# A change to a kernel

A Trainium2 kernel in raw Bass. Each change is traced through the code before it is run; then its result is given, and at the end why.

## The inputs

From the reference program:

~~~python
D_MODEL = 1024
BATCH = 1
SEQ = 512
DEPTH = 1
D_MIX = D_MODEL
D_ATTN = D_MIX // 2
D_CONV = D_MIX - D_ATTN
N_HEADS = 8
HEAD_DIM = D_ATTN // N_HEADS
CONV_WIDTH = 3
MOBA_BLOCK = 256
MOBA_TOPK = 3
Q_CHUNK = 64
ROPE_THETA = 10000.0
EPS = 1e-6
NEG = -1e30
kernel_name = "hymba_moba_shortconv_adaln_block"
_drawn_inputs = setup_inputs
def setup_inputs(seed: int = 0) -> dict:
    key = jax.random.key(seed)
    ks = jax.random.split(key, 13)
    d_in_cols = 4 * D_ATTN + 4 * D_CONV
    x = jax.random.normal(ks[0], (BATCH, SEQ, D_MODEL), jnp.float32)
    c = jax.random.normal(ks[1], (BATCH, D_MODEL), jnp.float32)
    offsets = jax.random.randint(ks[2], (BATCH, 1), 0, 1024, dtype=jnp.int32)
    positions = jnp.arange(SEQ, dtype=jnp.int32)[None, :] + offsets
    w_ada = jax.random.normal(ks[3], (D_MODEL, 3 * D_MODEL), jnp.float32) * (0.5 * D_MODEL ** -0.5)
    b_ada = 0.01 * jax.random.normal(ks[4], (3 * D_MODEL,), jnp.float32)
    g_norm = 1.0 + 0.02 * jax.random.normal(ks[5], (D_MODEL,), jnp.float32)
    w_in = jax.random.normal(ks[6], (D_MODEL, d_in_cols), jnp.float32) * D_MODEL ** -0.5
    w_conv = jax.random.normal(ks[7], (CONV_WIDTH, D_CONV), jnp.float32) * CONV_WIDTH ** -0.5
    g_attn_out = 1.0 + 0.02 * jax.random.normal(ks[8], (D_ATTN,), jnp.float32)
    g_conv_out = 1.0 + 0.02 * jax.random.normal(ks[9], (D_CONV,), jnp.float32)
    w_out = jax.random.normal(ks[10], (D_MIX, D_MODEL), jnp.float32) * D_MIX ** -0.5
    g_final = 1.0 + 0.02 * jax.random.normal(ks[11], (D_MODEL,), jnp.float32)
    return {"x": x, "c": c, "positions": positions, "w_ada": w_ada, "b_ada": b_ada,
            "g_norm": g_norm, "w_in": w_in, "w_conv": w_conv, "g_attn_out": g_attn_out,
            "g_conv_out": g_conv_out, "w_out": w_out, "g_final": g_final}
def setup_inputs(seed=0):
    import zlib
    import numpy as np
    out = dict(_drawn_inputs(seed))
    spreads = {}
    factors = {'b_ada': 6.272, 'g_norm': 7.543, 'g_attn_out': 8.0, 'g_conv_out': 8.0, 'g_final': 2.824}
    for name, (base, spread) in spreads.items():
        noise = np.random.default_rng([zlib.crc32(name.encode()), seed]).standard_normal(out[name].shape)
        drawn = base * np.exp(spread * noise) if base else spread * noise
        out[name] = __import__('jax').numpy.asarray(drawn.astype(out[name].dtype))
    for name, factor in factors.items():
        out[name] = (out[name] * factor).astype(out[name].dtype)
    return out
~~~

## The kernel

This version passes the check below. Parts that the changes do not touch are left out, as marked.

~~~python
import concourse.bass as bass
from concourse import mybir
from contextlib import ExitStack
F32 = mybir.dt.float32
F32R = mybir.dt.float32r
I32 = mybir.dt.int32
ALU = mybir.AluOpType
ACT = mybir.ActivationFunctionType
P = 128
BANK = 512
HD = 64
TAPS = 3
EPS = 1e-6
# ... lines 14 to 18 left out
C_B, C_GN, C_GA, C_GC, C_WC, C_SIGN, C_INVF, N_PRM = 0, 24, 32, 36, 40, 52, 64, 96
# ... lines 20 to 22 left out
NU = len(UNITS)
W_CONV0, W_ATTN0, NSLOT = NU, NU + 4, NU + 8
# ... lines 25 to 34 left out
def build(nc, x, c, pos, prm_d, ada_d, whead_d, wslots_d, gfin_d, out):
    S, D = x.shape
    KT, TT, NP = D // P, S // P, 4
    assert S == BANK and KT == 8 and TT == 4 and D == 2 * BANK
    NADA = KT + 4
    S_AT = {3: 0, 2: 512, 0: 896, 1: 1024}
    T_AT = {0: 0, 1: 512, 3: 896, 2: 1024}
    S_ORDER = [2, 0, 3, 1]
    TRI = 1280
    SB, TB = [2 * BANK, 5 * BANK], 5 * BANK
    V_BANK = [3, 4, 5, 6]
# ... lines 46 to 51 stand in the diff
            return nc.alloc_sbuf_tensor_at(name, [P, *shape], dt, offset=offset)
        def room(size):
            offset = cursor[0]
            cursor[0] = (offset + size + 31) // 32 * 32
            return offset
        def sb(name, shape, dt=F32):
            size = 4
            for n in shape:
                size *= n
            return at(name, room(size), shape, dt)
        def sem(name):
            return ctx.enter_context(nc.semaphore(name))
        base = cursor[0]
        h_hi = sb("h_hi", [KT, S], F32R)
        h_lo = sb("h_lo", [KT, S], F32R)
        wa_hi = at("wa_hi", base, [4, D], F32R)
        wa_lo = at("wa_lo", base + 16384, [4, D], F32R)
        base = room(6 * 8192)
        w_hi = [at(f"w_hi{i}", base + 8192 * i, [D], F32R) for i in range(6)]
        w_lo = [at(f"w_lo{i}", base + 8192 * i + 4096, [D], F32R) for i in range(6)]
        raw = [sb(f"raw{i}", [D]) for i in range(3)]
        base = cursor[0]
        cos_t, sin_t = sb("cos_t", [S]), sb("sin_t", [S])
        m1, m2 = sb("m1", [S]), sb("m2", [S])
        rq, rk = sb("rq", [S]), sb("rk", [S])
        qd = sb("qd", [2, S], F32R)
        x2 = at("x2", base, [TT, D])
        ang, turns = at("ang", base + 4096, [TT, 32]), at("turns", base + 4096 + 512, [TT, 32])
        posf = at("posf", base + 4096 + 1024, [TT])
        sin_k, cos_k = at("sin_k", base + 8192, [TT, P]), at("cos_k", base + 10240, [TT, P])
        qt = sb("qt", [2, S], F32R)
        base = cursor[0]
        kd = sb("kd", [2, S], F32R)
        om = at("om", base, [2, BANK])
# ... lines 86 to 92 stand in the diff
        xt = at("xt", base, [TT, D])
        ya_hi, ya_lo = at("ya_hi", base, [NP, S], F32R), at("ya_lo", base + 8192, [NP, S], F32R)
        probs = [sb(f"probs{h}", [TRI]) for h in range(2)]
        pt_hi, pt_lo = sb("pt_hi", [TRI], F32R), sb("pt_lo", [TRI], F32R)
        cz, zc, yc = sb("cz", [S]), sb("zc", [S]), sb("yc", [S])
        u = sb("u", [S + TAPS - 1])
        base = cursor[0]
        yc_hi, yc_lo = sb("yc_hi", [NP, S], F32R), sb("yc_lo", [NP, S], F32R)
        yc_raw, ya_raw = sb("yc_raw", [NP, S]), sb("ya_raw", [NP, S])
        ada = [at(f"ada{i}", base + 8192 * i, [2, D]) for i in range(4)]
        base = cursor[0]
        ytmp, za = sb("ytmp", [S]), sb("za", [S])
        crow = at("crow", base, [D])
        sq = sb("sq", [2, S])
        base = cursor[0]
        sqsum = sb("sqsum", [2, S])
        x_junk = at("x_junk", base, [D])
        mask = sb("mask", [S])
        ident, ones = sb("ident", [P]), sb("ones", [P])
        base = cursor[0]
        gate = sb("gate", [D])
        mod_junk = at("mod_junk", base, [D])
        base = cursor[0]
        gfin = sb("gfin", [D])
        c_bc = at("c_bc", base, [D])
        prm = sb("prm", [N_PRM])
        posi = sb("posi", [TT], I32)
        gs, sh, b1 = sb("gs", [KT]), sb("sh", [KT]), sb("b1", [KT])
        gcol = sb("gcol", [KT])
        ssx, ssx_e, rstd = sb("ssx", [TT]), sb("ssx_e", [TT]), sb("rstd", [TT])
        nhalf = sb("nhalf", [8])
        rmin, psums, prec = sb("rmin", [8]), sb("psums", [8]), sb("prec", [8])
        ssy, rsy = sb("ssy", [2, TT]), sb("rsy", [2, TT])
        ss2, fin_e, fin = sb("ss2", [16]), sb("fin_e", [TT]), sb("fin", [TT])
        assert cursor[0] <= nc.sbuf_usable_end, (cursor[0], nc.sbuf_usable_end)
        ps = ctx.enter_context(nc.psum_tensor("ps", [P, 8 * BANK], F32))
        def bank(b, lo=0, hi=BANK, p0=0, p1=P):
            return ps[p0:p1, b * BANK + lo:b * BANK + hi]
        c_in, pos_in, prm_in, gfin_in = sem("c_in"), sem("pos_in"), sem("prm_in"), sem("gfin_in")
        x_in = [sem(f"x_in{m}") for m in range(TT)]
        a0_in = [sem(f"a0_in{i}") for i in range(2)]
        ada_in = [sem(f"ada_in{i}") for i in range(4)]
        raw_in = [sem(f"raw_in{i}") for i in range(3)]
        x2_in, out_done = [sem(f"x2_in{m}") for m in range(TT)], sem("out_done")
        out_left = sem("out_left")
        pool_step, ident_ok, mask_ok, ones_ok, u0_ok = (sem("pool_step"), sem("ident_ok"), sem("mask_ok"),
                                                        sem("ones_ok"), sem("u0_ok"))
        c_silu, cb_out, cb_ok = sem("c_silu"), sem("cb_out"), sem("cb_ok")
        x_sq, x_rstd, x_norm, x_norm3, x_tr = sem("x_sq"), sem("x_rstd"), sem("x_norm"), sem("x_norm3"), sem("x_tr")
        angle, trig_k, trig_tr, trig_ok = sem("angle"), sem("trig_k"), sem("trig_tr"), sem("trig_ok")
        mod_step, b1_ok = sem("mod_step"), sem("b1_ok")
        h_ok, hhi_ok, hlo_ok = sem("h_ok"), sem("hhi_ok"), sem("hlo_ok")
        hw_hi0, hw_hi, hw_lo, chunk_done, head_out = sem("hw_hi0"), sem("hw_hi"), sem("hw_lo"), sem("chunk_done"), sem("head_out")
        s_hi, s_lo, unit_out = sem("s_hi"), sem("s_lo"), sem("unit_out")
        v_hi, v_lo = sem("v_hi"), sem("v_lo")
        rope_m, rope_r, q_split, k_split, qk_lo = (sem("rope_m"), sem("rope_r"), sem("q_split"), sem("k_split"),
                                                   sem("qk_lo"))
        dup_q, dup_k = sem("dup_q"), sem("dup_k")
        scores, row_min, exps, rec_ok, p_norm = sem("scores"), sem("row_min"), sem("exps"), sem("rec_ok"), sem("p_norm")
        p_tr, p_hi, p_lo, pv_out = sem("p_tr"), sem("p_hi"), sem("p_lo"), sem("pv_out")
        y_tmp, y_attn, za_ok, ya_gated = sem("y_tmp"), sem("y_attn"), sem("za_ok"), sem("ya_gated")
        c_copy, u_ok, tap_ok, y_conv = sem("c_copy"), sem("u_ok"), sem("tap_ok"), sem("y_conv")
        zc_ok, yc_gated = sem("zc_ok"), sem("yc_gated")
# ... lines 156 to 166 stand in the diff
            return raw[r % 3], raw_in[r % 3], 16 * (r // 3 + 1)
        def slot_place(n):
            if n >= W_ATTN0:
                return wa_hi[:, n - W_ATTN0, :], wa_lo[:, n - W_ATTN0, :]
# ... lines 171 to 177 left out
        def ada_place(j):
            i = j % 4 if j < KT else j % 2
            before = [jj for jj in range(1, j) if (jj % 4 if jj < KT else jj % 2) == i]
            return ada[i], ada_in[i], 16 * (len(before) + 1)
        def group(g):
            return (yc_raw, yc_hi, yc_lo) if g == 0 else (ya_raw, ya_hi, ya_lo)
# ... lines 184 to 187 left out
        def _(sp):
            def load_raw(r, src, wide):
# ... lines 190 to 192 left out
                elif r >= KT + 3:
                    sp.wait_ge(s_lo, r - KT - 2)
                sp.dma_start(dst[:, 0:wide], src).then_inc(arrived, 16)
            def load_ada(j):
                dst, arrived, _ = ada_place(j)
                if j >= 4:
                    sp.wait_ge(mod_step, 2 * ((j - 4 if j < 10 else j - 2) + 1))
# ... lines 200 to 202 left out
            sp.dma_start(prm[:, :], prm_d).then_inc(prm_in, 16)
# ... lines 204 to 253 left out
        def _(act):
# ... lines 255 to 262 left out
            def head_w(j):
                src, arrived, count = raw_place(j)
# ... lines 265 to 267 left out
                nc.scalar.activation(w_hi[j % 4][:, 0:HEAD_W], src[:, 0:HEAD_W], ACT.Copy).then_inc(hw_hi, 1)
            def slot(n):
                src, arrived, count = raw_place(KT + n)
                act.wait_ge(arrived, count)
                if 2 <= n < 5:
                    act.wait_ge(chunk_done, n + 3)
                elif n == 5:
                    act.wait_ge(head_out, 7)
                elif n >= W_ATTN0:
                    act.wait_ge(unit_out, NU)
                elif n >= 6:
                    act.wait_ge(unit_out, n - 5)
                nc.scalar.activation(slot_place(n)[0], src[:, :], ACT.Copy).then_inc(s_hi, 1)
# ... lines 281 to 284 left out
            for src, dst in ((ang, sin_k), (turns, cos_k)):
                nc.scalar.activation(dst[:, :, :].rearrange("p m (r f) -> p m r f", r=4),
                                     src[:, :, :].unsqueeze(2).broadcast_to([P, TT, 4, 32]), ACT.Sin).then_inc(trig_k, 1)
            square_x(3)
            act.wait_ge(x_rstd, TT)
            nc.scalar.activation(xt[:, TT - 1, :], xt[:, TT - 1, :], ACT.Copy, scale=rstd[:, TT - 1:TT]).then_inc(x_norm3, 1)
            act.wait_ge(trig_tr, 1)
            nc.scalar.activation(sin_t[:, :], bank(2), ACT.Copy, scale=prm[:, C_SIGN:C_SIGN + 1]).then_inc(trig_ok, 1)
            for j in range(KT):
                if j:
                    head_w(j)
                act.wait_ge(mod_step, 2 * j + 2)
                act.wait_ge(x_tr, j + 1)
                if j >= 2:
                    act.wait_ge(hlo_ok, j - 1)
                nc.scalar.activation(h_hi[:, j], bank(0), ACT.Identity, scale=gs[:, j:j + 1],
                                     bias=sh[:, j:j + 1]).then_inc(hhi_ok, 1)
                if j == 0:
                    nc.scalar.activation(cos_t[:, :], bank(3), ACT.Copy).then_inc(trig_ok, 1)
                nc.scalar.activation(h32[:, j % 2], bank(0), ACT.Identity, scale=gs[:, j:j + 1],
                                     bias=sh[:, j:j + 1]).then_inc(h_ok, 1)
                if j >= KT - 2:
                    slot(j - (KT - 2))
            def q_high(p):
                act.wait_ge(rope_r, 2 * p + 1)
                act.wait_ge(dup_q, 64 * p)
                nc.scalar.activation(qt[:, 0], rq[:, :], ACT.Copy, scale=-(HD ** -0.5)).then_inc(q_split, 1)
            def k_high(p):
                act.wait_ge(rope_r, 2 * p + 2)
                act.wait_ge(dup_k, 64 * p)
                nc.scalar.activation(kt[:, 0], rk[:, :], ACT.Copy).then_inc(k_split, 1)
            def value_high(m):
                act.wait_ge(head_out, 3 + m)
                nc.scalar.activation(v2[:, m, :, 0:HD], bank(V_BANK[m]).rearrange("p (h d) -> p h d", d=HD),
                                     ACT.Copy).then_inc(v_hi, 1)
            def copy_c(p):
# ... lines 321 to 325 left out
                nc.scalar.activation(cz[:, :], bank(7 if p == 0 else U[f"C{p}"] % 2), ACT.Copy).then_inc(c_copy, 1)
            def silu(name):
                n, p = U[name], int(name[2])
                to, ok, used = (zc, zc_ok, yc_gated) if name[1] == "C" else (za, za_ok, ya_gated)
                act.wait_ge(unit_out, n + 1)
                act.wait_ge(used, p)
                nc.scalar.activation(to[:, :], bank(n % 2), ACT.Silu).then_inc(ok, 1)
            def exponents(p, h):
                for n, i in enumerate(S_ORDER):
                    e = 4 * h + n
                    a, w = S_AT[i], P * (i + 1)
                    act.wait_ge(row_min, 8 * p + e + 1)
                    nc.scalar.activation(probs[h][:, a:a + w], probs[h][:, a:a + w], ACT.Exp, scale=-1.0,
                                         bias=rmin[:, e:e + 1], accum_out=psums[:, e:e + 1]).then_inc(exps, 1)
            def probs_high(p, h):
                act.wait_ge(p_tr, 2 * p + h + 1)
                act.wait_ge(pv_out, 2 * p + h)
                nc.scalar.activation(pt_hi[:, :], ps[:, TB:TB + TRI], ACT.Copy).then_inc(p_hi, 1)
            def other_half(p, h):
                act.wait_ge(pv_out, 2 * p + h + 1)
                act.wait_ge(y_attn, 2 * p)
                src = bank(2, p0=64, p1=128) if h == 0 else bank(3, p0=0, p1=64)
                nc.scalar.activation(ytmp[64 * h:64 * h + 64, :], src, ACT.Copy).then_inc(y_tmp, 1)
            def square_y(g, p):
                if g == 0:
                    act.wait_ge(y_conv, p + 1)
                    src = yc[:, :]
                else:
                    act.wait_ge(y_attn, 2 * p + 2)
                    src = ya_raw[:, p]
# ... lines 356 to 370 stand in the diff
            q_high(0)
            k_high(0)
            value_high(2)
            value_high(3)
# ... lines 375 to 421 left out
            probs_high(2, 0)
            slot(19)
            other_half(2, 0)
            probs_high(2, 1)
# ... lines 426 to 444 stand in the diff
            slot(27)
# ... lines 446 to 464 stand in the diff
                                     accum_out=ss2[:, e:e + 1]).then_inc(x2_sq, 1)
            def scale_left(m):
                act.wait_ge(fin_rs, m + 1)
                if m < TT - 1:
                    act.wait_ge(x2_g, m + 1)
                else:
                    act.wait_ge(x2_left, 1)
                nc.scalar.activation(x2[:, m, 0:BANK], x2[:, m, 0:BANK], ACT.Copy,
                                     scale=fin[:, m:m + 1]).then_inc(fin_left, 1)
            for e in range(len(PIECES) - 1):
# ... lines 475 to 480 left out
            nc.scalar.dma_start(out[m * P:(m + 1) * P, 0:BANK], x2[:, m, 0:BANK]).then_inc(out_left, 16)
        @block.gpsimd
        def _(pool):
            nc.gpsimd.memset(ident[:, :], 0.0).then_inc(pool_step, 1)
# ... lines 485 to 490 left out
            nc.gpsimd.affine_select(out=mask[:, S - P:S], in_=mask[:, S - P:S], compare_op=ALU.is_ge, fill=MASKED,
                                    base=0, pattern=[[-1, P]], channel_multiplier=1).then_inc(mask_ok, 1)
            for m in range(TT):
                pool.wait_ge(x_sq, m + 1)
                nc.gpsimd.tensor_scalar(ssx_e[:, m:m + 1], ssx[:, m:m + 1], EPS, None, ALU.add).then_inc(pool_step, 1)
# ... lines 496 to 498 left out
            def slot(n):
                src = raw_place(KT + n)[0]
                hi, lo = slot_place(n)
                pool.wait_ge(s_hi, n + 1)
                nc.gpsimd.tensor_tensor(lo, src[:, :], hi.bitcast(F32), ALU.subtract).then_inc(s_lo, 1)
            def add_square(g, p):
                pool.wait_ge(sq_ok[g], p + 1)
                if p >= 2:
                    pool.wait_ge(sq_add[g], p - 1)
                nc.gpsimd.tensor_tensor(sqsum[:, g], sqsum[:, g], sq[:, g], ALU.add).then_inc(sq_add[g], 1)
# ... lines 509 to 520 stand in the diff
            add_square(0, 1)
            slot(12)
            slot(13)
# ... lines 524 to 527 left out
            slot(17)
            add_square(0, 2)
            slot(18)
# ... lines 531 to 552 stand in the diff
                    if m == 0:
                        pool.wait_ge(gfin_in, 16)
                    nc.gpsimd.tensor_tensor(x2[:, m, 0:BANK], x2[:, m, 0:BANK], gfin[:, 0:BANK], ALU.mult
                                            ).then_inc(x2_g, 1)
# ... lines 557 to 560 left out
        def _(dve):
            nc.vector.memset(ones[:, :], 1.0).then_inc(ones_ok, 1)
            nc.vector.memset(u[:, 0:TAPS - 1], 0.0).then_inc(u0_ok, 1)
            steps = [0]
            def step(ins):
                ins.then_inc(angle, 1)
                steps[0] += 1
                dve.wait_ge(angle, steps[0])
            dve.wait_ge(pos_in, 16)
            dve.wait_ge(prm_in, 16)
            nc.vector.scalar_tensor_tensor(out=b1[:, :], in0=prm[:, C_B + KT:C_B + 2 * KT], scalar=1.0,
                                           in1=prm[:, C_GN:C_GN + KT], op0=ALU.add, op1=ALU.mult).then_inc(b1_ok, 1)
            nc.vector.tensor_copy(posf[:, :], posi[:, :]).then_inc(b1_ok, 1)
            dve.wait_ge(b1_ok, 2)
            for m in range(TT):
                ins = nc.vector.tensor_scalar(ang[:, m, :], prm[:, C_INVF:C_INVF + 32], posf[:, m:m + 1], None, ALU.mult)
            step(ins)
            step(nc.vector.tensor_scalar(turns[:, :, :], ang[:, :, :], TWO_PI_INV, ROUND, ALU.mult, ALU.add))
            step(nc.vector.tensor_scalar(turns[:, :, :], turns[:, :, :], ROUND, None, ALU.subtract))
            for piece in pieces:
                step(nc.vector.scalar_tensor_tensor(out=ang[:, :, :], in0=turns[:, :, :], scalar=-piece,
                                                    in1=ang[:, :, :], op0=ALU.mult, op1=ALU.add))
            step(nc.vector.tensor_scalar(ang[:, :, :], ang[:, :, :], PI_BELOW, -PI_BELOW, ALU.min, ALU.max))
            step(nc.vector.scalar_tensor_tensor(out=turns[:, :, :], in0=ang[:, :, :], scalar=-1.0,
                                                in1=ang[:, :, :], op0=ALU.mult, op1=ALU.min))
            nc.vector.tensor_scalar(turns[:, :, :], turns[:, :, :], PI / 2, None, ALU.add).then_inc(angle, 1)
            def mod_half(j, two):
                if j == 0:
                    src = ada[0]
                    dve.wait_ge(a0_in[two], 16)
                else:
                    src, arrived, count = ada_place(j)
                    dve.wait_ge(arrived, count)
                if j == 0:
                    dve.wait_ge(cb_out, 2)
                if j == 1 and two == 0:
                    dve.wait_ge(cb_ok, 2)
                if j or two:
                    dve.wait_ge(mod_step, 2 * j + two)
                c_rows = c_bc[:, :] if j else ps[:, 4 * BANK:6 * BANK]
                if j < KT and two == 0:
                    to, factor, first = gs[:, j:j + 1], prm[:, C_GN + j:C_GN + j + 1], b1[:, j:j + 1]
                elif j < KT:
                    to, factor, first = sh[:, j:j + 1], 1.0, prm[:, C_B + j:C_B + j + 1]
                else:
                    at = 2 * (j - KT) + two
                    to, factor, first = gcol[:, at:at + 1], 1.0, prm[:, C_B + 2 * KT + at:C_B + 2 * KT + at + 1]
                dve.tensor_tensor_reduce(mod_junk[:, :], src[:, two, :], c_rows, factor, first, ALU.mult, ALU.add,
                                         to).then_inc(mod_step, 1)
            def scale_x(m):
                dve.wait_ge(x_rstd, m + 1)
                nc.vector.tensor_scalar(xt[:, m, :], xt[:, m, :], rstd[:, m:m + 1], None, ALU.mult).then_inc(x_norm, 1)
            scale_x(0)
            scale_x(1)
            scale_x(2)
            mod_half(0, 0)
            mod_half(0, 1)
            src, arrived, count = raw_place(0)
            dve.wait_ge(arrived, count)
            nc.vector.tensor_copy(w_hi[0][:, 0:HEAD_W], src[:, 0:HEAD_W]).then_inc(hw_hi0, 1)
            for i in range(2):
                nc.vector.tensor_copy(c_bc[:, i * BANK:(i + 1) * BANK], bank(4 + i)).then_inc(cb_ok, 1)
            for j in range(KT):
                if j:
                    for two in range(2):
                        mod_half(j, two)
                dve.wait_ge(hw_hi if j else hw_hi0, j if j else 1)
                nc.vector.tensor_tensor(w_lo[j % 4][:, 0:HEAD_W], raw_place(j)[0][:, 0:HEAD_W],
                                        w_hi[j % 4][:, 0:HEAD_W].bitcast(F32), ALU.subtract).then_inc(hw_lo, 1)
                dve.wait_ge(hhi_ok, j + 1)
                dve.wait_ge(h_ok, j + 1)
                nc.vector.tensor_tensor(h_lo[:, j], h32[:, j % 2], h_hi[:, j].bitcast(F32), ALU.subtract
                                        ).then_inc(hlo_ok, 1)
            def rope(name):
# ... lines 635 to 648 left out
                to = rk if k else rq
                nc.vector.tensor_tensor(m1[:, :], bank(b), cos_t[:, :], ALU.mult)
                nc.vector.tensor_tensor(m2[0:64, :], bank(b, p0=64, p1=128), sin_t[64:128, :], ALU.mult)
                nc.vector.tensor_tensor(m2[64:128, :], bank(b, p0=0, p1=64), sin_t[0:64, :], ALU.mult).then_inc(rope_m, 1)
                dve.wait_ge(rope_m, count + 1)
                nc.vector.tensor_tensor(to[:, :], m1[:, :], m2[:, :], ALU.add).then_inc(rope_r, 1)
# ... lines 655 to 661 left out
            def k_low(p):
# ... lines 663 to 665 left out
                nc.vector.tensor_tensor(kt[:, 1], rk[:, :], kt[:, 0].bitcast(F32), ALU.subtract).then_inc(qk_lo, 1)
# ... lines 667 to 670 left out
            def conv_taps(p):
# ... lines 672 to 679 left out
                for i in range(TAPS):
                    wc = prm[:, C_WC + NP * i + p:C_WC + NP * i + p + 1]
                    if i == 0:
                        ins = nc.vector.tensor_scalar(yc[:, :], u[:, 0:S], wc, None, ALU.mult)
                    else:
                        dve.wait_ge(tap_ok, 3 * p + i)
                        ins = nc.vector.scalar_tensor_tensor(out=yc[:, :], in0=u[:, i:i + S], scalar=wc, in1=yc[:, :],
# ... lines 687 to 692 left out
            def conv_gated(p):
                dve.wait_ge(zc_ok, p + 1)
                dve.wait_ge(y_conv, p + 1)
                nc.vector.scalar_tensor_tensor(out=yc_raw[:, p], in0=yc[:, :], scalar=prm[:, C_GC + p:C_GC + p + 1],
                                               in1=zc[:, :], op0=ALU.mult, op1=ALU.mult).then_inc(yc_gated, 1)
            def least(p, h):
# ... lines 699 to 702 left out
                for n, i in enumerate(S_ORDER):
# ... lines 704 to 707 left out
                    dve.tensor_tensor_reduce(probs[h][:, a:a + w], mask[:, S - w:S], ps[:, SB[h] + a:SB[h] + a + w], 1.0,
                                             3.0e38, ALU.add, ALU.min, rmin[:, e:e + 1]).then_inc(row_min, 1)
            def normalise(p, h):
# ... lines 711 to 713 left out
                for n, i in enumerate(S_ORDER):
                    a, w = S_AT[i], P * (i + 1)
                    e = 4 * h + n
                    ins = nc.vector.tensor_scalar(probs[h][:, a:a + w], probs[h][:, a:a + w], prec[:, e:e + 1], None,
                                                  ALU.mult)
                ins.then_inc(p_norm, 1)
            def probs_low(p, h):
                dve.wait_ge(p_hi, 2 * p + h + 1)
                nc.vector.tensor_tensor(pt_lo[:, :], ps[:, TB:TB + TRI], pt_hi[:, :].bitcast(F32), ALU.subtract
                                        ).then_inc(p_lo, 1)
            def join_halves(p, h):
                dve.wait_ge(y_tmp, 2 * p + h + 1)
                a, b = 64 * h, 64 * h + 64
                nc.vector.tensor_tensor(ya_raw[a:b, p], ytmp[a:b, :], bank(2 + h, p0=a, p1=b), ALU.add).then_inc(y_attn, 1)
            def attn_gated(p):
                dve.wait_ge(za_ok, p + 1)
                dve.wait_ge(sq_ok[1], p + 1)
                dve.wait_ge(y_attn, 2 * p + 2)
                nc.vector.scalar_tensor_tensor(out=ya_raw[:, p], in0=ya_raw[:, p], scalar=prm[:, C_GA + p:C_GA + p + 1],
# ... lines 733 to 746 stand in the diff
            value_low(1)
            q_low(0)
            k_low(0)
# ... lines 750 to 806 left out
            least(3, 0)
            least(3, 1)
            conv_taps(3)
# ... lines 810 to 841 stand in the diff
                nc.vector.tensor_scalar(fin_e[:, m:m + 1], ss2[:, e:e + 1], ss2[:, e + 1:e + 2], EPS,
                                        ALU.add, ALU.add).then_inc(fin_sum, 1)
            def scale_right(m):
# ... lines 845 to 847 left out
                nc.vector.scalar_tensor_tensor(out=x2[:, m, BANK:], in0=x2[:, m, BANK:], scalar=fin[:, m:m + 1],
                                               in1=gfin[:, BANK:], op0=ALU.mult, op1=ALU.mult).then_inc(fin_right, 1)
            for e in range(len(PIECES)):
# ... lines 851 to 857 stand in the diff
                    scale_right((e - 3) // 2)
                if e == 7:
                    dve.wait_ge(x2_sq, 7)
                    nc.vector.tensor_tensor(x2[:, 3, 0:BANK], x2[:, 3, 0:BANK], gfin[:, 0:BANK], ALU.mult
# ... lines 862 to 868 stand in the diff
        @block.tensor
        def _(pe):
            def mm3(o, a_hi, a_lo, b_hi, b_lo, start, stop):
# ... lines 872 to 876 left out
            for i in range(2):
                nc.tensor.matmul(bank(4 + i), ones[0:1, :], crow[0:1, i * BANK:(i + 1) * BANK], start=True, stop=True
# ... lines 879 to 881 left out
            def keep_warm(w):
                nc.tensor.matmul(bank(7, 0, w), ident[:, :], mask[:, 0:w], start=True, stop=True)
            keep_warm(BANK)
            pe.wait_ge(trig_k, 2)
            for b, src in ((2, sin_k), (3, cos_k)):
                for m in range(TT):
                    ins = nc.tensor.transpose(bank(b, m * P, (m + 1) * P), src[:, m, :], ident[:, :])
            ins.then_inc(trig_tr, 1)
            def x_tile(j):
                if j:
                    pe.wait_ge(h_ok, j)
                for m in range(TT):
# ... lines 894 to 899 left out
                    ins = nc.tensor.transpose(bank(0, m * P, (m + 1) * P), xt[:, m, j * P:(j + 1) * P], ident[:, :])
                ins.then_inc(x_tr, 1)
# ... lines 902 to 912 left out
            def head_chunk(j):
# ... lines 914 to 926 left out
                if j == KT - 1:
                    pe.wait_ge(hlo_ok, j + 1)
                    for o, a_hi, a_lo, b_hi, b_lo, _ in head_operands(j):
                        nc.tensor.matmul(o, a_hi, b_lo, start=False, stop=False)
                        ins = nc.tensor.matmul(o, a_lo, b_hi, start=False, stop=True)
# ... lines 932 to 939 left out
                for o, a_hi, a_lo, b_hi, b_lo, channel_rows in head_operands(j):
                    if channel_rows:
                        ins = nc.tensor.matmul(o, a_hi, b_lo, start=False, stop=False)
                    else:
                        ins = nc.tensor.matmul(o, a_lo, b_hi, start=False, stop=False)
# ... lines 945 to 949 left out
            def unit(name):
                n = U[name]
                hi, lo = slot_place(n)
# ... lines 953 to 959 left out
                for k in range(KT):
                    cols = slice(k * P, (k + 1) * P)
                    ins = mm3(bank(n % 2), hi[:, cols], lo[:, cols], h_hi[:, k], h_lo[:, k], k == 0, k == KT - 1)
                ins.then_inc(unit_out, 1)
            def score(p):
                pe.wait_ge(dup_q, 64 * p + 64)
                pe.wait_ge(dup_k, 64 * p + 64)
                if p:
                    pe.wait_ge(y_attn, 2 * p)
# ... lines 969 to 973 left out
                for n, i in enumerate(S_ORDER):
                    w = P * (i + 1)
                    t = slice(i * P, (i + 1) * P)
                    for term, (a, b) in enumerate(((1, 0), (0, 1), (0, 0))):
                        for h in range(2):
                            rows = slice(HD * h, HD * h + HD)
                            o = ps[:, SB[h] + S_AT[i]:SB[h] + S_AT[i] + w]
                            ins = nc.tensor.matmul(o, qd[rows, a, t], kd[rows, b, 0:w], start=(term == 0), stop=(term == 2))
                            if n and term == 2:
                                ins.then_inc(scores, 1)
            def transpose_probs(p, h):
                pe.wait_ge(p_norm, 2 * p + h + 1)
                if h == 0:
                    pe.wait_ge(row_min, 8 * p + 8)
                for i in range(TT):
                    for j in range(i + 1):
                        a = S_AT[i] + j * P
                        o = TB + T_AT[j] + (i - j) * P
                        ins = nc.tensor.transpose(ps[:, o:o + P], probs[h][:, a:a + P], ident[:, :])
                ins.then_inc(p_tr, 1)
            def values(p, h):
                pe.wait_ge(p_hi, 2 * p + h + 1)
                pe.wait_ge(row_min, 8 * p + 8)
                for n, pt in enumerate((pt_hi, pt_lo)):
                    if n:
                        pe.wait_ge(p_lo, 2 * p + h + 1)
                    for j in range(TT):
                        ins = nc.tensor.matmul(bank(2 + h, j * P, BANK), v2[:, j, 2 * p + h, :],
                                               pt[:, T_AT[j]:T_AT[j] + S - j * P],
# ... lines 1003 to 1036 stand in the diff
            score(0)
            unit("K1")
            unit("ZC0")
            transpose_probs(0, 0)
# ... lines 1041 to 1066 left out
            values(2, 1)
            unit("C3")
            score(3)
            unit("H3")
# ... lines 1071 to 1079 stand in the diff
            values(3, 1)
# ... lines 1081 to 1110 stand in the diff
    import numpy as np
    D, A = 1024, 512
    w_in, w_ada = v["w_in"], v["w_ada"]
    start = {"Q": 0, "K": A, "V": 2 * A, "ZA": 3 * A, "B": 4 * A, "C": 5 * A, "H": 6 * A, "ZC": 7 * A}
# ... lines 1115 to 1123 left out
    for j in range(12):
        for two in range(2):
            at = (1 - two) * D + j * P
# ... lines 1127 to 1133 left out
    prm = np.zeros((P, N_PRM), np.float32)
# ... lines 1135 to 1161 left out
~~~

## The check

Each version is built for the chip and then run in the instruction-level simulator with its race detector on. The run must end, and the outputs must be finite and agree with the reference within bounds. A version can fail by a data race, a semaphore race, a deadlock, NaN or inf, wrong values, a read of memory that it has not written, or a refusal by the build. The simulator fills memory that was never written with NaN and refuses most reads of bytes that still belong to an earlier tile. The race detector takes semaphore waits and drains, with what follows from them, as order. Queue order serves between TensorE's matmuls and transposes, except in the row-tile case below; on another engine it does not order a compute instruction's write after an earlier compute instruction's read, whatever the distance. It also counts as data races, when nothing orders them, two engines on one PSUM bank and 32-partition quadrant, reads included; two matmuls from different row tiles of one tiling mode into one bank and quadrant; and two Pool instructions in which different Q7 cores both read or both write the same 16 partitions, the cores being counted from each operand's start partition. A wait on an engine's compute instruction covers its earlier compute instructions. Most reads of SBUF or PSUM bytes last written under another tensor's name are refused, padding included.

## Change 1, to the kernel above

~~~diff
--- before.py
+++ after.py
@@ -46,6 +46,8 @@
     PIECES = [(0, 0, 512, 5), (0, 512, 1024, 6), (1, 0, 512, 7), (1, 512, 1024, 4), (2, 0, 512, 1),
               (2, 512, 1024, 0), (3, 0, 512, 2), (3, 512, 768, 3), (3, 768, 1024, 5)]
     gate_d = nc.dram_tensor("gate_row", [P, KT], F32, kind="Internal").ap()
+    CONV = PIECES[:7] + [(3, 512, 1024, 3)]
+    NC = len(CONV)
     with ExitStack() as ctx:
         cursor = [(nc.sbuf_base + 31) // 32 * 32]
         def at(name, offset, shape, dt=F32):
@@ -86,7 +88,6 @@
         base = cursor[0]
         kt = sb("kt", [2, S], F32R)
         h32 = at("h32", base, [2, S])
-        diag = at("diag", base, [TT, P])
         sq_junk = at("sq_junk", base + 2048, [BANK])
         base = cursor[0]
         v2 = sb("v2", [TT, 8, P], F32R)
@@ -156,11 +157,10 @@
         READ_BY = {"C": c_copy, "H": u_ok, "B": y_conv, "ZC": zc_ok, "ZA": za_ok}
         sq_ok = [sem("sqc_ok"), sem("sqa_ok")]
         sq_add = [sem("sqc_add"), sem("sqa_add")]
-        ssq_out, ssq_ok, rs_ok, diag_ok, bc_out = (sem("ssq_out"), sem("ssq_ok"), sem("rs_ok"), sem("diag_ok"),
-                                                   sem("bc_out"))
-        y_norm, y_hi, y_lo = sem("y_norm"), sem("y_hi"), sem("y_lo")
+        ssq_out, ssq_ok, rs_ok = sem("ssq_out"), sem("ssq_ok"), sem("rs_ok")
+        y_hi, yc_low_ok, ya_low_ok = sem("y_hi"), sem("yc_low_ok"), sem("ya_low_ok")
         gate_out, gate_in = sem("gate_out"), sem("gate_in")
-        acc_out, om_ok, x2_ok, x2_sq, x2_g = sem("acc_out"), sem("om_ok"), sem("x2_ok"), sem("x2_sq"), sem("x2_g")
+        acc_out, om_ok, x2_ok, x2_sq, x2_g = [sem("acc_conv"), sem("acc_attn")], sem("om_ok"), sem("x2_ok"), sem("x2_sq"), sem("x2_g")
         part_ok, x2_left = sem("part_ok"), sem("x2_left")
         fin_sum, fin_rs, fin_left, fin_right = sem("fin_sum"), sem("fin_rs"), sem("fin_left"), sem("fin_right")
         def raw_place(r):
@@ -356,15 +356,14 @@
                 if p >= 2:
                     act.wait_ge(sq_add[g], p - 1)
                 nc.scalar.activation(sqsum[:, g] if p == 0 else sq[:, g], src, ACT.Square).then_inc(sq_ok[g], 1)
-            def y_high(g):
-                for p in range(NP):
-                    act.wait_ge(y_norm, NP * g + p + 1)
-                    nc.scalar.activation(group(g)[1][:, p], group(g)[0][:, p], ACT.Copy).then_inc(y_hi, 1)
-            def y_diag(g):
-                act.wait_ge(rs_ok, g + 1)
-                for m in range(TT):
-                    ins = nc.scalar.activation(diag[:, m, :], ident[:, :], ACT.Copy, scale=rsy[:, g, m:m + 1])
-                ins.then_inc(diag_ok, 1)
+            def y_high(g, p):
+                if g == 0:
+                    act.wait_ge(yc_gated, p + 1)
+                    act.wait_ge(mod_step, 2 * NADA)
+                else:
+                    act.wait_ge(ya_gated, p + 1)
+                    act.wait_ge(pv_out, 2 * NP)
+                nc.scalar.activation(group(g)[1][:, p], group(g)[0][:, p], ACT.Copy).then_inc(y_hi, 1)
             slot(2)
             value_high(0)
             value_high(1)
@@ -426,19 +425,21 @@
             k_high(3)
             silu("ZC2")
             slot(20)
+            y_high(0, 0)
             other_half(2, 1)
             square_y(1, 2)
             copy_c(3)
             slot(21)
+            y_high(0, 1)
             exponents(3, 0)
             slot(22)
             exponents(3, 1)
             slot(23)
+            y_high(0, 2)
             square_y(0, 3)
             slot(24)
             silu("ZC3")
             probs_high(3, 0)
-            y_diag(0)
             slot(25)
             slot(26)
             silu("ZA2")
@@ -446,19 +447,20 @@
             slot(28)
             other_half(3, 0)
             probs_high(3, 1)
-            y_high(0)
+            y_high(0, 3)
             silu("ZA3")
             other_half(3, 1)
             square_y(1, 3)
+            for p in range(3):
+                y_high(1, p)
             slot(W_ATTN0)
             slot(W_ATTN0 + 1)
-            y_diag(1)
             slot(W_ATTN0 + 2)
             slot(W_ATTN0 + 3)
-            y_high(1)
+            y_high(1, 3)
             def square_out(e):
                 m, lo, hi, _ = PIECES[e]
-                act.wait_ge(x2_ok, e + 1)
+                act.wait_ge(x2_ok, NC + e + 1)
                 if e:
                     act.wait_ge(x2_sq, e)
                 nc.scalar.activation(sq_junk[:, 0:hi - lo], x2[:, m, lo:hi], ACT.Square, scale=D ** -0.5,
@@ -509,12 +511,10 @@
             def y_rstd(g):
                 pool.wait_ge(ssq_ok, g + 1)
                 nc.gpsimd.tensor_tensor(rsy[:, g, :], ssy[:, g, :], nhalf[:, 0:TT], ALU.pow).then_inc(rs_ok, 1)
-            def y_low(g):
-                for p in range(NP):
-                    pool.wait_ge(y_hi, NP * g + p + 1)
-                    raw_y, hi, lo = group(g)
-                    nc.gpsimd.tensor_tensor(lo[:, p], raw_y[:, p], hi[:, p].bitcast(F32), ALU.subtract
-                                            ).then_inc(y_lo, 1)
+            def y_low(p):
+                pool.wait_ge(y_hi, p + 1)
+                nc.gpsimd.tensor_tensor(yc_lo[:, p], yc_raw[:, p], yc_hi[:, p].bitcast(F32), ALU.subtract
+                                        ).then_inc(yc_low_ok, 1)
             pool.wait_ge(hlo_ok, KT)
             for n in range(12):
                 slot(n)
@@ -531,22 +531,25 @@
             slot(19)
             slot(20)
             add_square(1, 2)
-            for n in range(21, 24):
-                slot(n)
+            y_low(0)
+            slot(21)
+            y_low(1)
+            slot(22)
+            slot(23)
+            y_low(2)
             add_square(0, 3)
             slot(24)
-            y_rstd(0)
             slot(25)
             slot(26)
             slot(27)
             slot(28)
-            y_low(0)
+            y_low(3)
             add_square(1, 3)
+            y_rstd(0)
+            y_rstd(1)
             slot(29)
-            y_rstd(1)
             for n in range(30, NSLOT):
                 slot(n)
-            y_low(1)
             for m in range(TT):
                 if m < TT - 1:
                     pool.wait_ge(x2_sq, 2 * m + 1)
@@ -733,14 +736,8 @@
                                                in1=za[:, :], op0=ALU.mult, op1=ALU.mult).then_inc(ya_gated, 1)
             def y_sums(g):
                 dve.wait_ge(ssq_out, g + 1)
-                b = (4, 3)[g]
-                nc.vector.tensor_scalar(ssy[:, g, :], bank(b, 0, TT), 1.0 / (NP * P), EPS, ALU.mult, ALU.add
+                nc.vector.tensor_scalar(ssy[:, g, :], bank(3, TT * g, TT * g + TT), 1.0 / (NP * P), EPS, ALU.mult, ALU.add
                                         ).then_inc(ssq_ok, 1)
-            def y_scaled(g, p):
-                dve.wait_ge(bc_out, g + 1)
-                dve.wait_ge((yc_gated, ya_gated)[g], p + 1)
-                y = group(g)[0][:, p]
-                nc.vector.tensor_tensor(y, y, bank((4, 3)[g]), ALU.mult).then_inc(y_norm, 1)
             rope("Q0")
             rope("K0")
             value_low(0)
@@ -810,32 +807,43 @@
             normalise(3, 0)
             conv_out(3)
             normalise(3, 1)
-            y_sums(0)
             probs_low(3, 0)
             conv_gated(3)
             attn_gated(2)
-            for p in range(NP):
-                y_scaled(0, p)
             join_halves(3, 0)
             probs_low(3, 1)
             join_halves(3, 1)
-            y_sums(1)
             attn_gated(3)
+            def y_low(p):
+                dve.wait_ge(y_hi, NP + p + 1)
+                nc.vector.tensor_tensor(ya_lo[:, p], ya_raw[:, p], ya_hi[:, p].bitcast(F32), ALU.subtract
+                                        ).then_inc(ya_low_ok, 1)
+            def residual(g, e):
+                m, lo, hi, b = (CONV, PIECES)[g][e]
+                i = NC * g + e
+                dve.wait_ge(acc_out[g], e + 1)
+                if i == 0:
+                    dve.wait_ge(gate_in, 16)
+                if g == 0 and e % 2 == 0:
+                    dve.wait_ge(x2_in[m], 16)
+                if e == 0:
+                    dve.wait_ge(rs_ok, g + 1)
+                if i >= 2:
+                    dve.wait_ge(x2_ok, i - 1)
+                o = om[:, i % 2, 0:hi - lo]
+                nc.vector.scalar_tensor_tensor(out=o, in0=bank(b, 0, hi - lo), scalar=rsy[:, g, m:m + 1],
+                                               in1=gate[:, lo:hi], op0=ALU.mult, op1=ALU.mult).then_inc(om_ok, 1)
+                dve.wait_ge(om_ok, i + 1)
+                if i >= NC:
+                    dve.wait_ge(x2_ok, NC)
+                nc.vector.tensor_tensor(x2[:, m, lo:hi], x2[:, m, lo:hi], o, ALU.add).then_inc(x2_ok, 1)
             for p in range(NP):
-                y_scaled(1, p)
-            def residual(e):
-                m, lo, hi, b = PIECES[e]
-                dve.wait_ge(acc_out, e + 1)
-                if e == 0:
-                    dve.wait_ge(gate_in, 16)
-                if e < 2 * TT and e % 2 == 0:
-                    dve.wait_ge(x2_in[m], 16)
-                if e >= 2:
-                    dve.wait_ge(x2_ok, e - 1)
-                o = om[:, e % 2, 0:hi - lo]
-                nc.vector.tensor_tensor(o, bank(b, 0, hi - lo), gate[:, lo:hi], ALU.mult).then_inc(om_ok, 1)
-                dve.wait_ge(om_ok, e + 1)
-                nc.vector.tensor_tensor(x2[:, m, lo:hi], x2[:, m, lo:hi], o, ALU.add).then_inc(x2_ok, 1)
+                y_low(p)
+            y_sums(0)
+            for e in range(NC):
+                residual(0, e)
+                if e == 1:
+                    y_sums(1)
             def sum_out(m):
                 e = 2 * m
                 dve.wait_ge(x2_sq, e + 2)
@@ -851,7 +859,7 @@
                 if e == 8:
                     dve.wait_ge(x2_sq, 8)
                     nc.vector.tensor_scalar(ss2[:, 12:13], ss2[:, 6:7], ss2[:, 7:8], EPS, ALU.add, ALU.add).then_inc(part_ok, 1)
-                residual(e)
+                residual(1, e)
                 if e in (2, 4, 6):
                     sum_out((e - 2) // 2)
                 if e in (3, 5, 7):
@@ -862,7 +870,7 @@
                                             ).then_inc(x2_left, 1)
             m, lo, hi, _ = PIECES[-1]
             dve.wait_ge(part_ok, 1)
-            dve.wait_ge(x2_ok, len(PIECES))
+            dve.wait_ge(x2_ok, NC + len(PIECES))
             dve.tensor_tensor_reduce(om[:, 1, 0:hi - lo], x2[:, m, lo:hi], x2[:, m, lo:hi], 1.0 / D, ss2[:, 12:13], ALU.mult,
                                      ALU.add, fin_e[:, m:m + 1]).then_inc(fin_sum, 1)
             scale_right(TT - 1)
@@ -1003,34 +1011,25 @@
                                                start=(j == 0 and n == 0), stop=(j == TT - 1 and n == 1))
                 ins.then_inc(pv_out, 1)
             def y_squares(g):
-                b = (4, 3)[g]
                 pe.wait_ge(sq_add[g], NP - 1)
-                if g == 0:
-                    pe.wait_ge(row_min, 8 * NP)
-                else:
-                    pe.wait_ge(y_attn, 2 * NP)
+                pe.wait_ge(y_attn, 2 * NP)
                 for m in range(TT):
                     t = slice(m * P, (m + 1) * P)
-                    ins = nc.tensor.matmul(bank(b, m, m + 1), sqsum[:, g, t], ones[:, 0:1], start=True, stop=True)
+                    ins = nc.tensor.matmul(bank(3, TT * g + m, TT * g + m + 1), sqsum[:, g, t], ones[:, 0:1], start=True, stop=True)
                 ins.then_inc(ssq_out, 1)
-            def y_rows(g):
-                b = (4, 3)[g]
-                pe.wait_ge(diag_ok, g + 1)
-                for m in range(TT):
-                    ins = nc.tensor.matmul(bank(b, m * P, (m + 1) * P), ones[:, :], diag[:, m, :], start=True, stop=True)
-                ins.then_inc(bc_out, 1)
             def project(g, e, pairs=range(4)):
-                m, lo, hi, b = PIECES[e]
+                m, lo, hi, b = (CONV, PIECES)[g][e]
                 t = slice(m * P, (m + 1) * P)
                 _, y_h, y_l = group(g)
                 for p in pairs:
                     n = (W_ATTN0 if g else W_CONV0) + p
                     pe.wait_ge(s_lo, n + 1)
-                    pe.wait_ge(y_lo, NP * g + p + 1)
+                    pe.wait_ge((yc_low_ok, ya_low_ok)[g], p + 1)
                     w_h, w_l = slot_place(n)
                     ins = mm3(bank(b, 0, hi - lo), y_h[:, p, t], y_l[:, p, t], w_h[:, lo:hi], w_l[:, lo:hi],
-                              g == 0 and p == 0, g == 1 and p == NP - 1)
-                return ins
+                              p == 0, p == NP - 1)
+                if NP - 1 in pairs:
+                    ins.then_inc(acc_out[g], 1)
             unit("H0")
             unit("B0")
             unit("Q1")
@@ -1071,9 +1070,7 @@
             unit("B3")
             unit("ZC3")
             transpose_probs(3, 0)
-            y_squares(0)
             unit("ZA2")
-            y_rows(0)
             values(3, 0)
             transpose_probs(3, 1)
             unit("ZA3")
@@ -1081,30 +1078,25 @@
             for p in range(NP):
                 project(0, 0, [p])
                 project(0, 1, [p])
+            y_squares(0)
+            project(0, 2)
             y_squares(1)
-            project(0, 2)
-            pe.wait_ge(y_norm, NP)
             project(0, 3)
-            y_rows(1)
             pe.wait_ge(za_ok, 3)
             project(0, 4)
             pe.wait_ge(za_ok, 4)
             project(0, 5)
             pe.wait_ge(y_attn, 2 * NP - 1)
             project(0, 6)
+            pe.wait_ge(ssq_ok, 2)
+            project(0, 7)
+            pe.wait_ge(om_ok, 2)
             for p in range(NP):
-                for e in range(2):
-                    ins = project(1, e, [p])
-                    if p == NP - 1:
-                        ins.then_inc(acc_out, 1)
-            pe.wait_ge(y_norm, 2 * NP)
-            project(0, 7)
-            for e in range(2, 5):
-                project(1, e).then_inc(acc_out, 1)
-            pe.wait_ge(om_ok, 1)
-            project(0, 8)
-            for e in range(5, len(PIECES)):
-                project(1, e).then_inc(acc_out, 1)
+                project(1, 0, [p])
+                project(1, 1, [p])
+            for e in range(2, len(PIECES)):
+                pe.wait_ge(om_ok, e + 1)
+                project(1, e)
 _INS = ["x", "c", "positions", "w_ada", "b_ada", "g_norm", "w_in", "w_conv", "g_attn_out", "g_conv_out",
         "w_out", "g_final"]
 def host_layout(v):
~~~

### Trace

1. The hunks in order.
- Setup: adds `CONV` (eight pieces, banks 5,6,7,4,1,0,2,3) and `NC = 8`.
- SBUF: removes `diag`, which lay over `kt`.
- Semaphores: drops `diag_ok`, `bc_out`, `y_norm` and `y_lo`; adds `yc_low_ok` and `ya_low_ok`; makes `acc_out` a pair.
- ACT helpers: `y_high(g, p)` now handles one chunk and waits on the gated product.
- ACT order: conv highs are spread among the slots, three attention highs go before `slot(W_ATTN0)`, and `y_high(1, 3)` goes after `slot(W_ATTN0 + 3)`.
- `square_out`: waits `x2_ok` offset by NC.
- Pool: `y_low(p)` covers conv only; `y_rstd(0)` and `y_rstd(1)` both stand before `slot(29)`.
- DVE: `y_sums` reads bank 3, columns 0-3 and 4-7; `y_scaled` goes; attention `y_low`, two-group `residual` and new places for `y_sums` come in.
- PE: `y_squares` writes bank 3, `y_rows` goes, and `project` makes two separate groups with new waits.

2. The slot numbers must be fixed. ACT runs `slot(27)`, `slot(28)`, the half copies and highs, then `slot(W_ATTN0)`. Each slot increments `s_hi` once and Pool's `slot(n)` waits `s_hi` at n+1. So `W_ATTN0` = 29, and from `W_ATTN0 = NU + 4` and `NSLOT = NU + 8` it follows that NU = 25, `W_CONV0` = 25 and `NSLOT` = 33. The attention slots are 29, 30, 31 and 32.

3. Conv high and low parts. `yc_hi` and `yc_lo` lie over `ada`. `y_high(0, p)` waits `mod_step` at 2*12 = 24, the last read of `ada`, and `yc_gated` at p+1. Pool's `y_low(p)` waits `y_hi` at p+1, and the first four increments are the conv chunks in order, so its writes also follow the `ada` reads. This closes. Attention highs wait `pv_out` at 8, after every matmul that reads `v2`, under which `ya_hi` lies. This closes too.

4. PE banks for the first conv pieces. Banks 5, 6 and 7 held transposed probabilities. `values(3,1)` waited `p_hi` 8 and `p_lo` 8, the last ACT and DVE reads there. Bank 4 held scores of head 0, and `row_min` 32 was also waited. `project(0, 0)` and `(0, 1)` need `s_lo` 26 to 29 and `yc_low_ok` 1 to 4. Pool can give both before `y_rstd(0)`: slots 0 to 28 make `s_lo` 29, and `y_low(3)` needs only `y_hi` 4. PE therefore reaches `y_squares(0)`.

5. `y_squares(0)` waits `sq_add[0]` 3 and `y_attn` 8. The join of (3,1) is the eighth `y_attn`; it is behind nothing new on DVE. So `ssq_out` becomes 1. `y_squares(1)` needs `sq_add[1]` 3 from Pool's `add_square(1, 3)`, which stands before `y_rstd(0)`, so `ssq_out` becomes 2.

6. Does Pool pass `y_rstd(0)`? Its wait is `pool.wait_ge(ssq_ok, g + 1)`, that is 1. Only `y_sums` increments `ssq_ok`. On DVE the printed order is `attn_gated(3)`, then `for p in range(NP): y_low(p)`, then `y_sums(0)`. So all four attention lows must issue first. Trips: p=0 waits `y_hi` 5, p=1 waits 6, p=2 waits 7, p=3 waits `NP + p + 1` = 8.

7. Who gives `y_hi` 8? The conv highs give 1 to 4, and `for p in range(3): y_high(1, p)` gives 5, 6 and 7. The eighth is `y_high(1, 3)`, placed after ACT's `slot(W_ATTN0 + 3)` = `slot(32)`. So DVE can finish p=0, 1 and 2 while p=3 needs ACT to pass slot 32.

8. What does `slot(32)` need? `act.wait_ge(arrived, count)` for `raw_place(40)`: `raw[40 % 3]` = `raw[1]`, count 16*14 = 224. SP's load for r = 40 takes `elif r >= KT + 3: sp.wait_ge(s_lo, r - KT - 2)`, a wait for `s_lo` 30. Its buffer last held r = 37, slot 29, whose low part Pool must compute first. For comparison, r = 37 waits 27, r = 38 waits 28 and r = 39 waits 29. With Pool having run slots 0 to 28, `s_lo` is 29, so slots 29, 30 and 31 arrive and slot 32 does not. Lines 190-192 hide the earlier branch, but the reuse of `raw[1]` matches the printed one.

9. Could `s_lo` reach 30 otherwise? It is incremented in Pool's `slot`. Slot 29 stands after `add_square(1, 3)`, `y_rstd(0)` and `y_rstd(1)`. The thirtieth increment therefore sits behind `ssq_ok` 1, and then 2. The Trainium skill ("PSUM — Partial Sum Buffer") states that the GpSimd, ScalarE and VectorE queues are strict FIFO, so none of these instructions can overtake the blocked one.

10. The circle: Pool `y_rstd(0)` waits `ssq_ok` 1 from DVE `y_sums(0)`. DVE `y_low(3)`, in front of it, waits `y_hi` 8 from ACT `y_high(1, 3)`. ACT `slot(32)`, in front of that, waits the load r = 40. SP waits `s_lo` 30 from Pool `slot(29)`, which stands behind `y_rstd(0)`. Values at the stop: `s_lo` 29, `y_hi` 7, `ssq_ok` 0. Every schedule ends there. In the old order `y_sums(1)` stood before anything depending on the attention highs, so Pool's `y_rstd(1)` did not close a circle.

11. Bank 3 conflict: `y_sums(0)` reads `bank(3, 0, 4)` on DVE after `ssq_out` 1, and `y_squares(1)` writes `bank(3, 4, 8)` on PE. PE waits `sq_add[1]` 3 and `y_attn` 8 and has no wait on `ssq_ok` 1; DVE waits only `ssq_out` 1. The same bank and quadrants are touched by two engines with no order, which would be a conflict. But `y_sums(0)` is never issued in this run, because `y_low(3)` blocks before it, so the pair does not meet.

12. Remaining places. `project(0, 7)` writes bank 3 after `ssq_ok` 2, so after both reads of the sums. `project(1, 0)` and `(1, 1)` follow `om_ok` 2, the conv reads of banks 5 and 6. For e = 2 to 7 the wait `om_ok` e+1 covers the conv piece on the same bank. For e = 8, bank 5, `om_ok` 9 covers attention piece 0. `residual` reads `rsy` after `rs_ok` g+1 and `x2` after `x2_ok` 8 for the second group. These close, though none is reached.

13. Weighing: the circle of step 10 holds on every schedule and comes before the DVE read of step 11. Nothing earlier in steps 3 to 5 shows a race. The forecast is a hang with Pool, DVE, ACT and SP waiting on one another, and PE at `project(0, 7)` waiting for `ssq_ok` 2.

Verdict before the run: it deadlocks (chance of passing: 3 in 100).

### Result

The version deadlocked.

~~~text
DeadlockException: Deadlock detected!
simulate(): machine quiescent with 13 timeline(s) still parked — deadlock:
  Core 0: PL waits for DVE, DVE waits for ACT, ACT waits for SP, SP waits for PL.
  Core 0: PL is stuck at I-877 (TensorTensor, kernel.py:513): ssq_ok (Sem186) is 0 and must be >= 1. DVE I-1406 (TensorScalarPtr, kernel.py:739) would add 1, but comes 1 instruction after I-1404, where DVE is stuck; 1 more instruction would add to it.
  Core 0: DVE is stuck at I-1404 (TensorTensor, kernel.py:819): y_hi (Sem188) is 7 and must be >= 8. ACT I-726 (Activation, kernel.py:366) would add 1, but comes 3 instructions after I-722, where ACT is stuck.
  Core 0: ACT is stuck at I-722 (EventSemaphore, just before kernel.py:280): raw_in1 (Sem115) is 2
~~~

## Trying a fix

Steps 6 to 10 found this: `ssq_ok` 0 is Pool's `y_rstd(0)`, `y_hi` 7 DVE's fourth `y_low`, and the `raw_in1` line, cut at "2", ACT's `slot(32)`. A repair must put both sums before the lows, and cure step 11's bank 3 pair, which this hid.

~~~diff
--- before.py
+++ after.py
@@ -736,5 +736,5 @@
                                                in1=za[:, :], op0=ALU.mult, op1=ALU.mult).then_inc(ya_gated, 1)
             def y_sums(g):
-                dve.wait_ge(ssq_out, g + 1)
+                dve.wait_ge(ssq_out, 2)
                 nc.vector.tensor_scalar(ssy[:, g, :], bank(3, TT * g, TT * g + TT), 1.0 / (NP * P), EPS, ALU.mult, ALU.add
                                         ).then_inc(ssq_ok, 1)
@@ -838,11 +838,10 @@
                     dve.wait_ge(x2_ok, NC)
                 nc.vector.tensor_tensor(x2[:, m, lo:hi], x2[:, m, lo:hi], o, ALU.add).then_inc(x2_ok, 1)
+            y_sums(0)
+            y_sums(1)
             for p in range(NP):
                 y_low(p)
-            y_sums(0)
             for e in range(NC):
                 residual(0, e)
-                if e == 1:
-                    y_sums(1)
             def sum_out(m):
                 e = 2 * m
~~~

Both `y_squares` need only conv lows, slots up to 28, the joins and `add_square(1, 3)`, none behind the moved sums. `ssq_ok` 2 frees Pool for slot 29, then load 40, slot 32 and the last attention high. Waiting for `ssq_out` 2 puts both DVE reads after both PE writes of bank 3, and `project(0, 7)` still follows `ssq_ok` 2. The remaining risk is an unprinted wait or a race in the output stage, which the stop hid; a pass is likely. Chance of passing: 87 in 100.

The patched version passed the check.

The run confirms that the deadlock is gone and that no race shows; it was not run on a chip. The patch cures the fault, giving up attention lows ahead of the sums and a `y_sums(0)` that waits for `ssq_out` 1 alone. The `ssq_out` edit was not tested alone. "must put both sums before the lows" is too strong: by the code, `slot(29)` ahead of `y_rstd(0)` also cuts the circle, and of the lows only the fourth waits for `y_hi` 8. "need only" leaves out `add_square(0, 3)`, which precedes `slot(24)`.

## Why change 1 failed

The deciding rule is that each queue issues in its written order, so a wait blocks everything behind it; the Trainium skill's PSUM page calls the ACT, DVE and Pool queues strict FIFO. Before the change, `y_sums(0)` stood ahead of everything that waited for an attention high, and `slot(29)` ahead of `y_rstd(1)`. A chip would hang as well, since no missing increment can come from elsewhere.

The trace in hindsight. The forecast was right. Step 10 decided it, with steps 6 to 9 supplying the counts.

Step 8 rested partly on the left-out branch at the start of `load_raw`. The message's link from ACT to SP to Pool settles that doubt. Step 2's slot numbers were inferred, since `UNITS` is not printed.

Step 11's bank 3 conflict holds by the code, but no run showed it: the failing run stopped before the DVE read, and the patched version makes both sums wait for `ssq_out` 2, after both PE writes.

To carry over. When a waiting instruction stands ahead of an increment on one queue, such as one that frees a buffer, and it, the producer of its semaphore or a wait ahead of that producer is moved or added, follow that semaphore back through every queue, buffer-reuse waits of the loader included. Check that no producer there stands behind a wait for an increment that the waiting instruction blocks.
